# FFN weight staging, deferred evacuation of the sevenfold down projection, and wait times in the norm chains

A Trainium2 kernel in Tile, reviewed for correctness before it was run.

## The reference

~~~python
import math
import jax, jax.numpy as jnp
from jax import lax
import numpy as np
D_MODEL = 1024
BATCH = 1
SEQ = 512
DEPTH = 2
D_FF = 2816
EPS = 1e-6
FOURIER_GROUPS = 8
FOURIER_GROUP_DIM = 128
FOURIER_WIDTH = FOURIER_GROUPS * FOURIER_GROUP_DIM
DIL_PAIRS = ((128, 1), (512, 4), (2048, 16))
DIL_HEADS_PER_GROUP = 2
DIL_HEAD_DIM = 64
DIL_HEADS = DIL_HEADS_PER_GROUP * len(DIL_PAIRS)
DIL_WIDTH = DIL_HEADS * DIL_HEAD_DIM
DIL_OUT_WIDTH = DIL_HEADS_PER_GROUP * DIL_HEAD_DIM
DIFF_HEADS = 4
DIFF_HEAD_DIM = 64
DIFF_QK_WIDTH = DIFF_HEADS * 2 * DIFF_HEAD_DIM
DIFF_V_DIM = 2 * DIFF_HEAD_DIM
DIFF_V_WIDTH = DIFF_HEADS * DIFF_V_DIM
SUBLN_EPS = 1e-5
Q_BLOCK = 128
IN_WIDTH = FOURIER_WIDTH + 3 * DIL_WIDTH + 2 * DIFF_QK_WIDTH + DIFF_V_WIDTH
N_BRANCHES = 3
NUM_BUCKETS = 32
MAX_DISTANCE = 1024
N_BIAS_HEADS = DIL_HEADS + DIFF_HEADS
NEG_INF = -1e30
kernel_name = "hybrid_gated_fourier_dilated_diff_encoder"
def rmsnorm(x, g, eps=EPS):
    xf = x.astype(jnp.float32)
    y = xf * lax.rsqrt(jnp.mean(xf * xf, axis=-1, keepdims=True) + eps)
    return (y * g.astype(jnp.float32)).astype(x.dtype)
def swiglu(h, w_gate, w_up, w_down):
    return (jax.nn.silu(h @ w_gate) * (h @ w_up)) @ w_down
def rel_bucket(rel):
    half = NUM_BUCKETS // 2
    max_exact = half // 2
    ret = jnp.where(rel > 0, half, 0)
    n = jnp.abs(rel)
    nf = jnp.maximum(n, 1).astype(jnp.float32)
    large = max_exact + (jnp.log(nf / max_exact) / math.log(MAX_DISTANCE / max_exact)
                         * (half - max_exact)).astype(jnp.int32)
    large = jnp.minimum(large, half - 1)
    return ret + jnp.where(n < max_exact, n, large)
def fourier_mix(a):
    Bsz, S, _ = a.shape
    ag = a.astype(jnp.float32).reshape(Bsz, S, FOURIER_GROUPS, FOURIER_GROUP_DIM)
    y = jnp.fft.fftn(ag, axes=(1, 3), norm="ortho").real
    return y.reshape(Bsz, S, FOURIER_WIDTH).astype(a.dtype)
def dilated_window_attention(q, k, v, bias_cols, window, dil):
    Bsz, S, H, dh = q.shape
    radius = window // (2 * dil)
    blk = radius
    L = S // dil
    nb = -(-L // blk)
    Lp = nb * blk
    def to_sub(t):
        t = t.reshape(Bsz, L, dil, H, dh).transpose(0, 2, 3, 1, 4)
        return jnp.pad(t, ((0, 0), (0, 0), (0, 0), (0, Lp - L), (0, 0)))
    def windows(t):
        tp = jnp.pad(to_sub(t), ((0, 0), (0, 0), (0, 0), (blk, blk), (0, 0)))
        tp = tp.reshape(Bsz, dil, H, nb + 2, blk, dh)
        return jnp.concatenate([tp[:, :, :, :-2], tp[:, :, :, 1:-1], tp[:, :, :, 2:]], axis=4)
    qs = to_sub(q).reshape(Bsz, dil, H, nb, blk, dh).astype(jnp.float32)
    kw = windows(k).astype(jnp.float32)
    vw = windows(v).astype(jnp.float32)
    i = jnp.arange(blk)[:, None]
    m = jnp.arange(3 * blk)[None, :]
    rel_t = m - blk - i
    bias = bias_cols[rel_bucket(rel_t * dil)].astype(jnp.float32)
    bias = jnp.transpose(bias, (2, 0, 1))
    tk = (jnp.arange(nb)[:, None, None] - 1) * blk + m[None]
    valid = (jnp.abs(rel_t) <= radius)[None] & (tk >= 0) & (tk < L)
    logits = jnp.einsum('bdhjqc,bdhjkc->bdhjqk', qs, kw) * (dh ** -0.5)
    logits = logits + bias[None, None, :, None]
    logits = jnp.where(valid, logits, NEG_INF)
    lse = jax.nn.logsumexp(logits, axis=-1)
    p = jnp.exp(logits - lse[..., None])
    o = jnp.einsum('bdhjqk,bdhjkc->bdhjqc', p, vw)
    o = o.reshape(Bsz, dil, H, Lp, dh)[:, :, :, :L].transpose(0, 3, 1, 2, 4).reshape(Bsz, S, H, dh)
    lse = lse.reshape(Bsz, dil, H, Lp)[:, :, :, :L].transpose(0, 3, 1, 2).reshape(Bsz, S, H)
    return o, lse
def dilated_mixture(qb, kb, vb, rel_bias):
    Bsz, S, _ = qb.shape
    q = qb.reshape(Bsz, S, DIL_HEADS, DIL_HEAD_DIM)
    k = kb.reshape(Bsz, S, DIL_HEADS, DIL_HEAD_DIM)
    v = vb.reshape(Bsz, S, DIL_HEADS, DIL_HEAD_DIM)
    outs, lses = [], []
    for g, (window, dil) in enumerate(DIL_PAIRS):
        hs = slice(g * DIL_HEADS_PER_GROUP, (g + 1) * DIL_HEADS_PER_GROUP)
        o, lse = dilated_window_attention(q[:, :, hs], k[:, :, hs], v[:, :, hs],
                                          rel_bias[:, hs], window, dil)
        outs.append(o)
        lses.append(lse)
    o = jnp.stack(outs, axis=0)
    w = jax.nn.softmax(jnp.stack(lses, axis=0), axis=0)
    y = jnp.sum(w[..., None] * o, axis=0)
    return y.reshape(Bsz, S, DIL_OUT_WIDTH).astype(qb.dtype)
def diff_attention(qc, kc, vc, bias_cols, lam, subln_g, lam_init):
    Bsz, S, _ = qc.shape
    H, dh = DIFF_HEADS, DIFF_HEAD_DIM
    nq = S // Q_BLOCK
    qb = qc.reshape(Bsz, nq, Q_BLOCK, H, 2, dh).transpose(1, 0, 2, 3, 4, 5).astype(jnp.float32)
    kf = kc.reshape(Bsz, S, H, 2, dh).astype(jnp.float32)
    vf = vc.reshape(Bsz, S, H, DIFF_V_DIM).astype(jnp.float32)
    kpos = jnp.arange(S)
    scale = dh ** -0.5
    def one_block(args):
        j, qj = args
        qpos = j * Q_BLOCK + jnp.arange(Q_BLOCK)
        bias = bias_cols[rel_bucket(kpos[None, :] - qpos[:, None])].astype(jnp.float32)
        bias = jnp.transpose(bias, (2, 0, 1))
        logits = jnp.einsum('bqhmc,bkhmc->bhmqk', qj, kf) * scale + bias[None, :, None]
        p = jax.nn.softmax(logits, axis=-1)
        a = p[:, :, 0] - lam * p[:, :, 1]
        return jnp.einsum('bhqk,bkhe->bqhe', a, vf)
    o = lax.map(one_block, (jnp.arange(nq), qb))
    o = o.transpose(1, 0, 2, 3, 4).reshape(Bsz, S, H, DIFF_V_DIM)
    o = rmsnorm(o, subln_g, SUBLN_EPS) * (1.0 - lam_init)
    return o.reshape(Bsz, S, DIFF_V_WIDTH).astype(qc.dtype)
def setup_inputs(seed: int = 0) -> dict:
    key = jax.random.key(seed)
    ks = jax.random.split(key, 26)
    def nrm(k, shape, fan_in):
        return jax.random.normal(k, shape, jnp.float32) * (fan_in ** -0.5)
    def gain(k, shape):
        return 1.0 + 0.05 * jax.random.normal(k, shape, jnp.float32)
    L = DEPTH
    return {
        "x": jax.random.normal(ks[0], (BATCH, SEQ, D_MODEL), jnp.float32),
        "g_ffn1": gain(ks[1], (L, D_MODEL)),
        "w_ffn1_gate": nrm(ks[2], (L, D_MODEL, D_FF), D_MODEL),
        "w_ffn1_up": nrm(ks[3], (L, D_MODEL, D_FF), D_MODEL),
        "w_ffn1_down": nrm(ks[4], (L, D_FF, D_MODEL), D_FF),
        "g_mix": gain(ks[5], (L, D_MODEL)),
        "w_in": nrm(ks[6], (L, D_MODEL, IN_WIDTH), D_MODEL),
        "w_gate": nrm(ks[7], (L, D_MODEL, N_BRANCHES * D_MODEL), D_MODEL),
        "b_gate": 0.02 * jax.random.normal(ks[8], (L, N_BRANCHES * D_MODEL), jnp.float32),
        "w_br_a": nrm(ks[9], (L, FOURIER_WIDTH, D_MODEL), FOURIER_WIDTH),
        "w_br_b": nrm(ks[10], (L, DIL_OUT_WIDTH, D_MODEL), DIL_OUT_WIDTH),
        "w_br_c": nrm(ks[11], (L, DIFF_V_WIDTH, D_MODEL), DIFF_V_WIDTH),
        "w_out": nrm(ks[12], (L, D_MODEL, D_MODEL), D_MODEL),
        "lam_q1": 0.1 * jax.random.normal(ks[13], (L, DIFF_HEAD_DIM), jnp.float32),
        "lam_k1": 0.1 * jax.random.normal(ks[14], (L, DIFF_HEAD_DIM), jnp.float32),
        "lam_q2": 0.1 * jax.random.normal(ks[15], (L, DIFF_HEAD_DIM), jnp.float32),
        "lam_k2": 0.1 * jax.random.normal(ks[16], (L, DIFF_HEAD_DIM), jnp.float32),
        "subln_g": gain(ks[17], (L, DIFF_V_DIM)),
        "rel_bias": 0.5 * jax.random.normal(ks[18], (NUM_BUCKETS, N_BIAS_HEADS), jnp.float32),
        "g_ffn2": gain(ks[19], (L, D_MODEL)),
        "w_ffn2_gate": nrm(ks[20], (L, D_MODEL, D_FF), D_MODEL),
        "w_ffn2_up": nrm(ks[21], (L, D_MODEL, D_FF), D_MODEL),
        "w_ffn2_down": nrm(ks[22], (L, D_FF, D_MODEL), D_FF),
        "g_final": gain(ks[23], (D_MODEL,)),
    }
def reference(x, g_ffn1, w_ffn1_gate, w_ffn1_up, w_ffn1_down, g_mix, w_in, w_gate, b_gate,
              w_br_a, w_br_b, w_br_c, w_out, lam_q1, lam_k1, lam_q2, lam_k2, subln_g,
              rel_bias, g_ffn2, w_ffn2_gate, w_ffn2_up, w_ffn2_down, g_final):
    Bsz, S, D = x.shape
    c0 = FOURIER_WIDTH
    c1 = c0 + DIL_WIDTH
    c2 = c1 + DIL_WIDTH
    c3 = c2 + DIL_WIDTH
    c4 = c3 + DIFF_QK_WIDTH
    c5 = c4 + DIFF_QK_WIDTH
    for l in range(DEPTH):
        x = x + 0.5 * swiglu(rmsnorm(x, g_ffn1[l]), w_ffn1_gate[l], w_ffn1_up[l], w_ffn1_down[l])
        u = rmsnorm(x, g_mix[l])
        p = u @ w_in[l]
        a_in = p[..., :c0]
        qb, kb, vb = p[..., c0:c1], p[..., c1:c2], p[..., c2:c3]
        qc, kc, vc = p[..., c3:c4], p[..., c4:c5], p[..., c5:]
        y_a = fourier_mix(a_in) @ w_br_a[l]
        y_b = dilated_mixture(qb, kb, vb, rel_bias[:, :DIL_HEADS]) @ w_br_b[l]
        lam_init = 0.8 - 0.6 * math.exp(-0.3 * l)
        lam = (jnp.exp(jnp.sum(lam_q1[l].astype(jnp.float32) * lam_k1[l].astype(jnp.float32)))
               - jnp.exp(jnp.sum(lam_q2[l].astype(jnp.float32) * lam_k2[l].astype(jnp.float32)))
               + lam_init)
        y_c = diff_attention(qc, kc, vc, rel_bias[:, DIL_HEADS:], lam, subln_g[l], lam_init) @ w_br_c[l]
        gates = jax.nn.sigmoid(u @ w_gate[l] + b_gate[l]).reshape(Bsz, S, N_BRANCHES, D)
        merged = gates[:, :, 0] * y_a + gates[:, :, 1] * y_b + gates[:, :, 2] * y_c
        x = x + merged @ w_out[l]
        x = x + 0.5 * swiglu(rmsnorm(x, g_ffn2[l]), w_ffn2_gate[l], w_ffn2_up[l], w_ffn2_down[l])
    return rmsnorm(x, g_final)
_drawn_inputs = setup_inputs
def setup_inputs(seed=0):
    import zlib
    import numpy as np
    out = dict(_drawn_inputs(seed))
    spreads = {}
    factors = {'b_gate': 8.0, 'lam_q1': 3.32, 'lam_k1': 2.879, 'lam_q2': 3.246, 'lam_k2': 3.84}
    for name, (base, spread) in spreads.items():
        noise = np.random.default_rng([zlib.crc32(name.encode()), seed]).standard_normal(out[name].shape)
        drawn = base * np.exp(spread * noise) if base else spread * noise
        out[name] = __import__('jax').numpy.asarray(drawn.astype(out[name].dtype))
    for name, factor in factors.items():
        out[name] = (out[name] * factor).astype(out[name].dtype)
    return out
~~~

## The kernel before

This version passed the check below.

Parts that the change does not touch are left out, as marked.

~~~python
import math
from collections import deque
from contextlib import ExitStack
import numpy as np
import concourse.bass as bass
import concourse.tile as tile
from concourse import mybir
from concourse._compat import with_exitstack
F32 = mybir.dt.float32
F32R = mybir.dt.float32r
AF = mybir.ActivationFunctionType
ALU = mybir.AluOpType
P = 128
S = 512
D = 1024
KD = D // P
DFF = 2816
NF = DFF // P
DEPTH = 2
NTB = S // P
EPS = 1e-6
SUBLN_EPS = 1e-5
NDIL = 2
NDIFF = 4
UNITS_IN_FLIGHT = 4
GATES_AHEAD = 4
HEAD_US = 6.0
BUCKETS = 32
MAXDIST = 1024
NEG = -1e30
FGROUPS = ((0, 12), (12, 22))
OH_DIFF, OH_D1, OH_D4, OH_D16, OH_N = 0, 1024, 2048, 2304, 2560
def _bucket(rel):
    half = BUCKETS // 2
    exact = half // 2
    n = np.abs(rel)
    nf = np.maximum(n, 1).astype(np.float32)
    large = exact + (
        np.log(nf / np.float32(exact)) / np.float32(math.log(MAXDIST / exact)) * np.float32(half - exact)
    ).astype(np.int32)
    large = np.minimum(large, half - 1)
    return np.where(rel > 0, half, 0) + np.where(n < exact, n, large)
def _onehot():
    oh = np.zeros((BUCKETS + 1, OH_N), np.float32)
    def put(col, rel, valid):
        if valid:
            oh[int(_bucket(np.array(rel))), col] = 1.0
        else:
            oh[BUCKETS, col] = 1.0
    for i in range(1023):
# ... lines 51 to 56 left out
def _dft():
    c = np.arange(P)
    th = 2 * np.pi * (np.outer(c, c) % P) / P
    chan = np.concatenate([np.cos(th), np.sin(th)], 1) / 256
    n = np.arange(256)
    j = np.arange(P)
    pos = []
    for par in (0, 1):
        ph = 2 * np.pi * (np.outer(n, 2 * j + par) % S) / S
        co, si = np.cos(ph), np.sin(ph)
        if par == 0:
            si[:, 0] = np.cos(np.pi * n)
        t = np.concatenate([co, si], 1) * (1 - 2 * par)
        pos.append(t.reshape(2, P, 256).transpose(1, 0, 2).reshape(P, 512))
    return chan.astype(np.float32), np.stack(pos).astype(np.float32)
class Estimate:
    def __init__(self):
        self.time = self.ready = 0.0
    def pe(self, us):
        self.time += us
        self.ready = self.time + 0.1
    def engine(self, raw, fixed, each):
        return _Engine(self, raw, fixed, each)
class _Engine:
    def __init__(self, est, raw, fixed, each):
        self.est, self.raw, self.fixed, self.each, self.free = est, raw, fixed, each, 0.0
    def __getattr__(self, name):
        call = getattr(self.raw, name)
        def issue(out, *args, **kwargs):
            n = 1
# ... lines 87 to 93 left out
def encoder_kernel(ctx: ExitStack, tc: tile.TileContext, I: dict, out: bass.AP):
    nc = tc.nc
    T = nc.tensor
    cpool = ctx.enter_context(tc.tile_pool(name="consts", bufs=1))
    xpool = ctx.enter_context(tc.tile_pool(name="x", bufs=1))
    pairs = ctx.enter_context(tc.tile_pool(name="pairs", bufs=21))
    xspool = ctx.enter_context(tc.tile_pool(name="xs", bufs=KD))
    wpool = ctx.enter_context(tc.tile_pool(name="w", bufs=3))
    tpool = ctx.enter_context(tc.tile_pool(name="t", bufs=6))
    npool = ctx.enter_context(tc.tile_pool(name="n", bufs=1))
    spool = ctx.enter_context(tc.tile_pool(name="s", bufs=4))
    psum = ctx.enter_context(tc.tile_pool(name="ps", bufs=8, space=bass.MemoryType.PSUM))
    dram = ctx.enter_context(tc.tile_pool(name="dr", bufs=1, space=bass.MemoryType.DRAM))
    est = Estimate()
    V, A = est.engine(nc.vector, 0.07, 1.04e-3), est.engine(nc.scalar, 0.2, 0.83e-3)
    G = est.engine(nc.gpsimd, 0.2, 2.4e-3)
    uid = [0]
    def nm(s):
        uid[0] += 1
        return f"{s}{uid[0]}"
    def pair(dtype=F32R, shape=(2, 512)):
        return pairs.tile([P, *shape], dtype, tag="pair", name=nm("pr"))
    def xpair():
        return xspool.tile([P, 2, 512], F32R, tag="xs", name=nm("xs"))
    def tmp():
        return tpool.tile([P, 512], F32, tag="t", name=nm("t"))
    def tma():
        return tpool.tile([P, 512], F32, tag="ta", name=nm("ta"), bufs=7)
    def acc():
        return psum.tile([P, 512], F32, tag="acc", name=nm("acc"))
    def small(n, tag):
        return spool.tile([P, n], F32, tag=tag, name=nm(tag))
    def f(ap):
        return ap.bitcast(F32)
    def split(hi, lo, src):
        A.activation(hi, src, AF.Copy)
        V.tensor_tensor(lo, src, f(hi), op=ALU.subtract)
    def mm(ps, w, xx, start, stop, us):
        T.matmul(ps, w, xx, start=start, stop=stop)
        est.pe(us)
    def mm3(ps, w, xx, start, stop, us=0.216):
        mm(ps, w[1], xx[0], start, False, us)
        mm(ps, w[0], xx[1], False, False, us)
        mm(ps, w[0], xx[0], False, stop, us)
    class Op:
        def __init__(self, src, nb, body, sums=False):
            self.src, self.nb, self.body, self.sums = src, nb, body, sums
            self.w, self.done, self.at = None, False, 0.0
        def parts(self, n):
            hi = wpool.tile([P, 896], F32R, tag="whi", name=nm("whi"), bufs=5)
            lo = wpool.tile([P, 896], F32R, tag="wlo", name=nm("wlo"), bufs=4)
            return hi[:, :n], lo[:, :n]
        def load(self, cuts=1):
            n = self.nb * P
            raw = wpool.tile([P, 1792], F32, tag="raw", name=nm("raw"), bufs=2)
            if self.sums:
                q, m = n // 4, self.nb // 4
                w12 = wpool.tile([P, 256], F32, tag="w12", name=nm("w12"), bufs=2)[:, :q]
                nc.sync.dma_start(w12, self.src[:, :q])
                nc.sync.dma_start(raw[:, :3 * q], self.src[:, q:])
                yield
                r = raw[:, :7 * q].rearrange("p (s q) -> p s q", s=7)
                V.tensor_tensor(r[:, 3:5], r[:, 0:3:2], w12.unsqueeze(1).to_broadcast([P, 2, q]), op=ALU.add)
                V.tensor_tensor(r[:, 5], r[:, 3], r[:, 2], op=ALU.add)
                V.tensor_tensor(r[:, 6], r[:, 5], r[:, 1], op=ALU.add)
                self.w = []
                for i in range(m):
                    hl_ = [t.rearrange("p (s c) -> p s c", s=7) for t in self.parts(896)]
                    split(*hl_, r[:, :, i * P:(i + 1) * P])
                    self.w.append(hl_)
                yield
                return
            for c in range(cuts):
                cs = slice(n * c // cuts, n * (c + 1) // cuts)
                nc.sync.dma_start(raw[:, cs], self.src[:, cs])
                yield
            per = (self.nb + 1) // 2 * P
            self.w = []
            for a in range(0, n, per):
                e = min(n, a + per)
                hi, lo = self.parts(e - a)
                self.w.append((hi, lo))
                some = max(1, cuts // 2)
                for c in range(some):
                    cs = slice((e - a) * c // some, (e - a) * (c + 1) // some)
                    split(hi[:, cs], lo[:, cs], raw[:, a:e][:, cs])
                    if cuts > 1:
                        yield
            yield
        def weights(self):
            if self.w is None:
                deque(self.load(), 0)
            return self.w
    ops = deque()
    chains = []
    running = [None]
    def push(src, nb, body, sums=False):
        op = Op(src, nb, body, sums)
        ops.append(op)
        return op
    def spawn(gen, at=0.0):
        c = [at, gen]
        chains.append(c)
        return c
    def advance(c):
        est.ready = c[0]
        try:
            wait = next(c[1])
            c[0] = est.ready + wait
        except StopIteration:
            chains.remove(c)
    def fill():
        if running[0] is None:
            if not ops:
                return False
            op = ops.popleft()
            w = op.weights()
            if ops:
                est.ready = 0.0
                ops[0].weights()
            running[0] = (op, op.body(w))
        op, gen = running[0]
        if next(gen, False) is False:
            op.done, op.at = True, est.ready
            running[0] = None
        return True
    def step():
        ready = [c for c in chains if c[0] <= est.time]
        if ready:
            advance(min(ready, key=lambda c: c[0]))
        elif not fill():
            est.time = min(c[0] for c in chains)
    def until(op):
        while not op.done:
            step()
    def drain():
        while ops or running[0]:
            step()
    def finish(c):
        while c in chains:
            advance(c)
    def run(gens, inflight, at=0.0):
        gens = deque(gens)
        active = []
        while gens or active:
            active = [c for c in active if c in chains]
            if gens and len(active) < inflight:
                active.append(spawn(gens.popleft(), max(at, est.time)))
            elif active:
                step()
# ... lines 244 to 249 left out
    def project(ps, w, xs, k0=0, first=True, last=True):
        for k in range(len(xs)):
            mm3(ps, wk(w, k0 + k), xs[k], first and k == 0, last and k == len(xs) - 1)
            yield
    def seven(te, to, share):
        sh, sl, a = pair(), pair(), pair()
        if not share:
            share.append(pair())
            b = share[0][:, 0]
        else:
            b = share.pop()[:, 1]
        sh, sl, a = (t.rearrange("p a (b c) -> p (a b) c", b=2) for t in (sh, sl, a))
# ... lines 262 to 277 left out
    SEVEN = ((0, 0), (5, 5), (4, 3), (3, 4), (2, 6), (6, 2), (1, 1))
    def sevenfold(po, w, xs, first, last):
        for m, (ww, xx) in enumerate(zip(w, xs)):
            for i, (wi, xi) in enumerate(SEVEN):
                mm3(po[i // 2][:, i % 2 * 256:i % 2 * 256 + 256], (ww[0][:, wi], ww[1][:, wi]), xx[xi],
                    first and m == 0 and i % 2 == 0, last and m == len(xs) - 1 and (i % 2 == 1 or i == 6), 0.12)
                if i % 2:
                    yield
    vecs = cpool.tile([P, I["vecs"].shape[1]], F32, name="vecs")
    nc.sync.dma_start(vecs, I["vecs"])
    x = xpool.tile([P, KD, S], F32, name="x")
    ident = cpool.tile([P, P], F32, name="ident")
    ones = cpool.tile([P, 1], F32, name="ones")
    V.memset(ones, 1.0)
    ones_r = cpool.tile([P, P], F32R, name="ones_r")
    V.tensor_copy(ones_r, ones.to_broadcast([P, P]))
    mhalf = cpool.tile([P, 4], F32, name="mhalf")
    V.memset(mhalf, -0.5)
    halfb = cpool.tile([P, DEPTH * 24], F32, name="halfb")
    cosf = cpool.tile([P, P], F32, name="cosf")
    VEC_G, VEC_B, VEC_SUB = 0, (3 * DEPTH + 1) * KD, (3 * DEPTH + 1) * KD + DEPTH * 24
# ... lines 299 to 305 left out
    def rstd(ss, n, scale, eps, tag):
        v = small(4, tag + "v")
        V.tensor_scalar(v[:, :n], ss[:, :n], scale, eps, op0=ALU.mult, op1=ALU.add)
        r = small(4, tag + "r")
        G.tensor_tensor(r[:, :n], v[:, :n], mhalf[:, :n], op=ALU.pow)
        return r[:, :n]
    def diagonals(cols):
        n = cols.shape[1]
        ch = spool.tile([P, 4], F32R, tag="ch", name=nm("ch"))
        cl = small(4, "cl")
        split(ch[:, :n], cl[:, :n], cols)
        dg = pair()
        for i, c in enumerate((f(ch), cl)):
            V.tensor_tensor(dg[:, i, :n * P].rearrange("p (c q) -> p c q", c=n),
                            ident.unsqueeze(1).to_broadcast([P, n, P]),
                            c[:, :n].unsqueeze(2).to_broadcast([P, n, P]), op=ALU.mult)
        return dg
    def bcast(dg, n=NTB):
# ... lines 324 to 327 left out
    class Norm:
        def __init__(self, i):
            self.i, self.xs = i, [None] * KD
            self.n = 0
            self.chain = self.rows = None
            self.late = deque()
        def pairs(self, k):
            p = xpair()
            A.activation(p[:, 0], x[:, k, :], AF.Copy, scale=gain(self.i, k))
            V.scalar_tensor_tensor(p[:, 1], x[:, k, :], gain(self.i, k), f(p[:, 0]),
                                   op0=ALU.mult, op1=ALU.subtract)
            self.xs[k] = hl(p)
        def square(self, k):
            if self.n == 0:
                self.sum = npool.tile([P, 512], F32, tag="sum", name=nm("sum"))
                A.activation(self.sum, x[:, k, :], AF.Square)
            else:
                sq = tmp()
                A.activation(sq, x[:, k, :], AF.Square)
                V.tensor_add(self.sum, self.sum, sq)
            self.n += 1
            if self.n == KD:
                self.chain = spawn(self.stats(), est.ready)
        def stats(self):
            self.cols = rstd_cols(self.sum, 1.0 / D, EPS, "nr")
            yield 1.2
            dg = diagonals(self.cols)
            yield 0.1
            ps = bcast(dg)
            self.rows = npool.tile([P, 512], F32, tag="rows", name=nm("rows"))
            A.activation(self.rows, ps, AF.Copy)
        def block(self, k):
            self.pairs(k)
            self.square(k)
        def ready(self):
            finish(self.chain)
        def flush(self):
            while self.late:
                self.late.popleft()()
        def then(self, act):
            def wait():
                while self.rows is None:
                    yield 0.2
                self.flush()
            if self.rows is not None and not self.late:
                act()
                return
            self.late.append(act)
            if len(self.late) == 1:
                spawn(wait(), est.time)
            elif len(self.late) == 3:
                self.ready()
                self.flush()
    class LastNorm:
        def __init__(self):
            self.sum = [None, None]
        def block(self, k, half):
# ... lines 385 to 388 left out
            if k == 0:
                self.sum[half] = npool.tile([P, 256], F32, tag="sum", name=nm("sum"))
                V.tensor_copy(self.sum[half], sq[:, :256])
            elif k < KD - 1:
                V.tensor_add(self.sum[half], self.sum[half], sq[:, :256])
            else:
                spawn(self.finish(half, (self.sum[half], sq)), est.ready)
        def finish(self, half, parts):
            ss = acc()
            for c in range(2):
                for i, sq in enumerate(parts):
                    mm(ss[:, c:c + 1], sq[:, c * P:(c + 1) * P], ones, i == 0, i == 1, 0.21)
            dg = diagonals(rstd(ss, 2, 1.0 / D, EPS, "nr"))
            yield 1.2
            ps = bcast(dg, 2)
            for k in range(KD):
                o = tmp()
                V.tensor_mul(o[:, :256], x[:, k, half * 256:half * 256 + 256], ps[:, :256])
                nc.sync.dma_start(out[k * P:(k + 1) * P, half * 256:half * 256 + 256], o[:, :256])
            yield 0.0
    def ffn(l, which, norm, nxt):
        wg, wu, wd = (I[f"w_ffn{which}_{n}"][l] for n in ("gate", "up", "down"))
        wq = I[f"w_ffn{which}_quad"][l]
        hs = [None] * NF
        last = isinstance(nxt, LastNorm)
        forms = [not (last and j >= FGROUPS[1][0]) for j in range(NF)]
        share = []
        def tile_ops(j):
            pg = []
            def gate(w):
                pg.append(acc())
                yield from project(pg[0], w, norm.xs)
            def up(w):
                pu = acc()
                yield from project(pu, w, norm.xs)
                def act():
# ... lines 425 to 431 left out
                    if not forms[j]:
                        h = pair()
                        split(h[:, 0], h[:, 1], b)
                        hs[j] = hl(h)
                    else:
                        hs[j] = b
                        e = j - j % 2
                        if hs[e] is not None and hs[e + 1] is not None:
                            hs[e] = seven(hs[e], hs[e + 1], share)
                norm.then(act)
            push(wg[j], KD, gate)
            push(wu[j], KD, up)
        def down_ops(o, f0, f1, half=None):
            mid = (f0 + f1 + 1) // 2
            po = []
            cs = slice(0, 512) if half is None else slice(half * 256, half * 256 + 256)
            us = 0.216 if half is None else 0.108
            def part(a0, a1):
                def body(w):
                    if a0 == f0:
                        po.append(acc())
                    for k in range(a0, a1):
                        mm3(po[0][:, cs], wk(w, k - a0), [t[:, cs] for t in hs[k]], k == f0, k == f1 - 1, us)
                        yield
                    if a1 == f1:
                        V.scalar_tensor_tensor(x[:, o, cs], po[0][:, cs], 0.5, x[:, o, cs],
                                               op0=ALU.mult, op1=ALU.add)
                        if half is not None:
                            nxt.block(o, half)
                        elif f1 == NF:
                            nxt.block(o)
                push(wd[o][:, a0 * P:a1 * P], a1 - a0, body)
            part(f0, mid)
            part(mid, f1)
        def quad_ops(o, f0, f1):
            po = []
            def part(a0, a1):
                def body(w):
                    if a0 == f0:
                        po.extend(acc() for _ in range(4))
                    yield from sevenfold(po, w, [hs[k] for k in range(a0, a1, 2)], a0 == f0, a1 == f1)
                    if a1 == f1:
                        combine(po, o)
                        if f1 == NF:
                            nxt.block(o)
                            nxt.block(o + 1)
                push(wq[o // 2][:, a0 * 256:a1 * 256], 2 * (a1 - a0), body, True)
            for a0 in range(f0, f1, 4):
                part(a0, min(a0 + 4, f1))
        def combine(po, o):
            p1, p6, p7, p5, p3, p4, p2 = (po[i // 2][:, i % 2 * 256:i % 2 * 256 + 256] for i in range(7))
            h1, vu, c2, c1 = tmp()[:, :256], tmp(), tmp(), tmp()
            v, u = vu[:, :256], vu[:, 256:]
            A.activation(h1, p1, AF.Copy, scale=0.5)
            V.scalar_tensor_tensor(v, p6, 0.5, h1, op0=ALU.mult, op1=ALU.subtract)
            V.scalar_tensor_tensor(u, p7, 0.5, v, op0=ALU.mult, op1=ALU.add)
            V.scalar_tensor_tensor(c2.rearrange("p (t c) -> p t c", t=2),
                                   p5.unsqueeze(1).to_broadcast([P, 2, 256]), 0.5,
                                   vu.rearrange("p (t c) -> p t c", t=2), op0=ALU.mult, op1=ALU.add)
            V.scalar_tensor_tensor(c2[:, :256], p3, 0.5, c2[:, :256], op0=ALU.mult, op1=ALU.add)
            V.tensor_add(x[:, o + 1, :], x[:, o + 1, :], c2)
            V.scalar_tensor_tensor(c1[:, 256:], p4, 0.5, u, op0=ALU.mult, op1=ALU.subtract)
            V.scalar_tensor_tensor(c1[:, :256], p2, 0.5, h1, op0=ALU.mult, op1=ALU.add)
            V.tensor_add(x[:, o, :], x[:, o, :], c1)
        for f0, f1 in FGROUPS:
            for j in range(f0, f1):
                tile_ops(j)
            if forms[f0]:
                for o in range(0, KD, 2):
                    quad_ops(o, f0, f1)
            else:
                for half in (0, 1):
                    for o in range(KD):
                        down_ops(o, f0, f1, half)
    skewed = []
    def bias_tables():
        rel = cpool.tile([BUCKETS + 1, 10], F32, name="rel")
        V.memset(rel[BUCKETS:BUCKETS + 1, :], NEG)
        nc.sync.dma_start(rel[:BUCKETS, :], I["rel_bias"])
        vecd = dram.tile([10, OH_N], F32, name="vecd")
        for c in range(OH_N // 512):
            oh = tma()
            nc.sync.dma_start(oh[:BUCKETS + 1, :], I["c_onehot"][:, c * 512:(c + 1) * 512])
            yield 6.0
            ps = acc()
            mm(ps[:10, :], rel, oh[:BUCKETS + 1, :], True, True, 0.86)
            tb = tma()
            V.tensor_copy(tb[:10, :], ps[:10, :])
            nc.sync.dma_start(vecd[:, c * 512:(c + 1) * 512], tb[:10, :])
        for head in range(10):
            c0, n, step_, pitch = (
                (OH_D1, 1023, 4, 1536), (OH_D4, 255, 1, 384), (OH_D16, 255, 1, 384)
            )[head // 2] if head < 6 else (OH_DIFF, 1023, 1, 1152)
            sk = dram.tile([P, pitch], F32, name=f"skew{head}")
            nc.sync.dma_start(
                bass.AP(tensor=sk.tensor, offset=sk.offset, ap=[[pitch + step_, P], [1, n]]),
                bass.AP(tensor=vecd.tensor, offset=vecd.offset + head * OH_N + c0, ap=[[0, P], [1, n]]))
            skewed.append(sk)
            yield 3.0
    def toeplitz(dst, head, base, n):
        nc.sync.dma_start(dst, skewed[head][:, base:base + n])
    def token_major(l, norm, name, n, evict):
        ps = []
# ... lines 535 to 552 left out
    def feature_tile(l, norm, t, scale, use):
        def body(w):
# ... lines 555 to 558 left out
            if scale is None:
                V.tensor_mul(o, ps, norm.rows)
            else:
                V.scalar_tensor_tensor(o, ps, scale, norm.rows, op0=ALU.mult, op1=ALU.mult)
            use(o)
        return push(I["w_in"][l][t], KD, body)
    HALF = (slice(0, 64), slice(64, 128))
    def stack_query(view, q2, src):
        for m in range(2):
            own, other = HALF[m], HALF[1 - m]
            A.activation(view(q2[own, m]), src[own], AF.Copy)
            V.tensor_tensor(view(q2[other, m]), src[own], view(f(q2[own, m])), op=ALU.subtract)
    kzs = deque()
    for i in range(2):
        kz = cpool.tile([P, 2, 512], F32R, name=f"kz{i}")
        for m in range(2):
            nc.gpsimd.memset(f(kz[HALF[1 - m], m]), 0.0)
        kzs.append(kz)
    def stack_key(src):
        kz = kzs[0]
        kzs.rotate(1)
# ... lines 580 to 652 left out
    def dilated_inputs(l, norm):
        d = {}
        def values(ps):
# ... lines 656 to 661 left out
            vd = dram.tile([S, 256], F32, name=nm("vd"))
# ... lines 663 to 693 left out
    def dilated_bias(s):
# ... lines 695 to 698 left out
        return b0
    def dilated_unit(d, po, s, r, bias):
        q0, k0, q12, k12, v0, v12 = (d[n] for n in ("q0", "k0", "q12", "k12", "v0", "v12"))
        sl = slice(s * 64, s * 64 + 64)
# ... lines 703 to 739 left out
    def diff_inputs(l, norm):
        lam_init = 0.8 - 0.6 * math.exp(-0.3 * l)
        d = {"vc": [], "y": [None] * NDIFF}
        lq = tma()
        nc.sync.dma_start(lq[:, :256], bass.AP(tensor=I["lam"].tensor, offset=I["lam"].offset + l * 256,
                                               ap=[[0, P], [1, 256]]))
        e2 = small(2, "e2")
        lt = tma()
        for i in range(2):
            V.tensor_tensor_reduce(lt[:, :64], lq[:, 128 * i:128 * i + 64], lq[:, 128 * i + 64:128 * i + 128],
                                   1.0, 0.0, ALU.mult, ALU.add, e2[:, i:i + 1])
        A.activation(e2, e2, AF.Exp)
        nlam = d["nlam"] = small(1, "nlam")
        V.scalar_tensor_tensor(nlam, e2[:, 1:2], -lam_init, e2[:, 0:1], op0=ALU.add, op1=ALU.subtract)
        gs = d["gs"] = small(1, "gs")
        V.tensor_scalar(gs, vecs[:, VEC_SUB + l:VEC_SUB + l + 1], 1.0 - lam_init, None, op0=ALU.mult)
        def values(ps):
            for tb in range(NTB):
# ... lines 758 to 760 left out
                V.scalar_tensor_tensor(t[:, 1], ps[tb], r, f(t[:, 0]), op0=ALU.mult, op1=ALU.subtract)
                d["vc"].append(t)
        token_major(l, norm, "w_vc", 512, values)
        return d
    def diff_qk(l, norm, d, h):
        def keep(name):
            def use(t):
                if name == "q":
# ... lines 769 to 771 left out
                    stack_query(lambda ap: ap, d[name, h], t)
                else:
                    d[name, h] = stack_key(t)
            return use
        feature_tile(l, norm, 6 + h, 0.125, keep("q"))
        return feature_tile(l, norm, 10 + h, None, keep("k"))
    def diff_unit(d, h, b, hd):
        while not d["qk", h].done:
            yield 0.2
        est.ready = max(est.ready, d["qk", h].at)
        yield 0.0
        if "po" not in hd:
            hd["po"] = acc()
        bias, po, qp, kp = d["bias", h], hd["po"], d["q", h], d["k", h]
        bb, b2 = b // 2, b % 2
        bs = slice(b * P, (b + 1) * P)
        es = []
        z = small(2, "z2")
        for m in range(2):
# ... lines 791 to 793 left out
            mx = small(1, "mx")
            V.tensor_tensor_reduce(e, lg, bias[:, 384 - b * P:896 - b * P], -1.0, 3e38, ALU.add, ALU.min, mx)
            A.activation(e, e, AF.Exp, bias=mx, scale=-1.0, accum_out=z[:, m:m + 1])
            es.append(e)
        yield 0.1
        V.reciprocal(z, z)
        V.tensor_mul(z[:, 1:2], z[:, 1:2], d["nlam"])
        V.tensor_scalar(es[0], es[0], z[:, 0:1], None, op0=ALU.mult)
        V.scalar_tensor_tensor(es[0], es[1], z[:, 1:2], es[0], op0=ALU.mult, op1=ALU.add)
        yield 0.1
        if b2 == 0:
# ... lines 805 to 807 left out
        for c in range(NTB):
            T.transpose(tr[:, c * P:(c + 1) * P], es[0][:, c * P:(c + 1) * P], ident)
            est.pe(0.216)
        dst = slice(b2 * P, (b2 + 1) * P)
        tr3 = tr.rearrange("p (c q) -> p c q", c=NTB)
        A.activation(ah[:, :, dst], tr3, AF.Copy)
        V.tensor_tensor(al[:, :, dst], tr3, f(ah[:, :, dst]), op=ALU.subtract)
        hd["done"] = hd.get("done", 0) + 1
        if b2 == 0:
            return
        yield 0.1
        while hd["done"] < 2 * bb + 2:
            yield 0.5
        for c in range(NTB):
            hs = slice(h * P, (h + 1) * P)
            mm3(po[:, bb * 256:(bb + 1) * 256], (d["vc"][c][:, 0, hs], d["vc"][c][:, 1, hs]),
                (ah[:, c, :], al[:, c, :]), c == 0, c == NTB - 1, 0.108)
        if bb == 1:
            d["ln", h] = spawn(diff_norm(d, h, po), est.ready)
    def diff_norm(d, h, po):
        sq = tma()
        A.activation(sq, po, AF.Square)
        yield 0.1
        cols = rstd_cols(sq, 1.0 / P, SUBLN_EPS, "sr")
        yield 0.8
        dg = diagonals(cols)
        yield 0.1
        rb = bcast(dg)
        rs = tma()
        A.activation(rs, rb, AF.Copy)
        o = tma()
        V.scalar_tensor_tensor(o, po, d["gs"], rs, op0=ALU.mult, op1=ALU.mult)
        y = pair()
        split(y[:, 0], y[:, 1], o)
        d["y"][h] = hl(y)
    def gate(l, norm, b, o, use):
        def body(w):
            ps = acc()
            yield from project(ps, w, norm.xs)
            norm.ready()
            t = tmp()
            V.tensor_mul(t, ps, norm.rows)
            c = l * 24 + b * KD + o
            A.activation(t, t, AF.Tanh, bias=halfb[:, c:c + 1], scale=0.5)
            use(t)
        return push(I["w_gate"][l][b * KD + o], KD, body)
    def branch(src, nb, ys, use):
        def body(w):
            ps = acc()
            yield from project(ps, w, ys())
            use(ps)
        return push(src, nb, body)
    def mix(l, norm, nxt):
        chan, pos = fourier_tables()
        eos = [([], []), ([], [])]
# ... lines 863 to 877 left out
        def gated(t, y, out):
            V.scalar_tensor_tensor(out, t, 1.0, y, op0=ALU.add, op1=ALU.mult)
        def hold(b, o):
            return lambda t: ts[b].__setitem__(o, t)
        def keep(o):
# ... lines 883 to 887 left out
            return use
        def add(o):
            def use(y):
                t = ts[1][o]
# ... lines 892 to 897 left out
        c["qk", 0] = diff_qk(l, norm, c, 0)
        po = acc()
        bias = {}
        run([dilated_unit(dd, po, s, r, bias) for s in range(2) for r in range(4)], 2)
        yb = pair()
        A.activation(by4(yb[:, 0]), po.rearrange("p (r u) -> p r u", r=4), AF.Copy)
        V.tensor_tensor(by4(yb[:, 1]), po.rearrange("p (r u) -> p r u", r=4), by4(f(yb[:, 0])), op=ALU.subtract)
        until(c["qk", 0])
        o = 0
        for h in range(1, NDIFF + 1):
            if h < NDIFF:
                c["qk", h] = diff_qk(l, norm, c, h)
            for _ in range(2):
                gate(l, norm, 0, o, lambda t, o=o: gated(t, m[o], m[o]))
                gate(l, norm, 1, o, hold(1, o))
                branch(I["w_br_b"][l][o], 1, lambda: [hl(yb)], add(o))
                o += 1
        for o in range(GATES_AHEAD):
# ... lines 916 to 919 left out
        def merge(o):
            def use(y):
# ... lines 922 to 924 left out
                mp = pair()
                split(mp[:, 0], mp[:, 1], t)
                merged[o] = hl(mp)
            return use
# ... lines 929 to 936 left out
        def out_op(o):
            def body(w):
                ps = acc()
                yield from project(ps, w, merged)
                V.scalar_tensor_tensor(x[:, o, :], ps, 0.5, x[:, o, :], op0=ALU.mult, op1=ALU.add)
                nxt.block(o)
            push(I["w_out"][l][o], KD, body)
        for o in range(KD):
            out_op(o)
    norm, nxt = Norm(0), Norm(1)
    ffn(0, 1, norm, nxt)
    first = ops[0].load(4)
    for k in range(KD):
        if k % 2 == 0:
            next(first)
        nc.sync.dma_start(x[:, k, :], I["xT"][:, k, :])
    second = ops[1].load()
    next(second)
# ... lines 955 to 964 left out
    spawn(squares(), est.time)
    nc.sync.dma_start(ident, I["c_ident"])
    nc.sync.dma_start(cosf, I["c_chan"][:, :P])
    V.tensor_scalar(halfb, vecs[:, VEC_B:VEC_B + DEPTH * 24], 0.5, None, op0=ALU.mult)
    tables = spawn(bias_tables(), 40.0)
    for l in range(DEPTH):
        if l:
            ffn(l, 1, norm, nxt)
        drain()
        finish(tables)
        norm, nxt = nxt, Norm(3 * l + 2)
        mix(l, norm, nxt)
        norm, nxt = nxt, Norm(3 * l + 3) if l + 1 < DEPTH else LastNorm()
        ffn(l, 2, norm, nxt)
        drain()
        norm, nxt = nxt, Norm(3 * l + 4) if l + 1 < DEPTH else None
    while chains:
        step()
def _tiles(w):
    L, K, N = w.shape
    return w.reshape(L, K // P, P, N // P, P).transpose(0, 3, 2, 1, 4).reshape(L, N // P, P, K)
def _quads(w):
    L, K, N = w.shape
    b = w.reshape(L, K // 256, 2, P, N // 256, 2, P).transpose(0, 4, 3, 1, 2, 5, 6)
    q = np.stack([b[..., 0, 1, :], b[..., 0, 0, :], b[..., 1, 0, :], b[..., 1, 1, :]], 3)
    parts = [q[..., m:m + 2, :].reshape(L, N // 256, P, -1) for m in range(0, K // 256, 2)]
    return np.concatenate(parts, -1)
def _layout(i):
    L = DEPTH
    a = {}
    a["xT"] = i["x"][0].T.reshape(KD, P, S).transpose(1, 0, 2)
    for w in ("1", "2"):
        for n in ("gate", "up", "down"):
            a[f"w_ffn{w}_{n}"] = _tiles(i[f"w_ffn{w}_{n}"])
        a[f"w_ffn{w}_quad"] = _quads(i[f"w_ffn{w}_down"])
    wi = i["w_in"]
    a["w_in"] = _tiles(np.concatenate([wi[..., 1024:1792], wi[..., 2176:3200]], -1))
    for n, c0, c1 in (("w_a0", 0, 512), ("w_a1", 512, 1024), ("w_vb", 1792, 2176), ("w_vc", 3200, 3712)):
        w = wi[..., c0:c1]
        a[n] = w.reshape(L, 4, 2, P, c1 - c0).transpose(0, 1, 3, 2, 4).reshape(L, 4, P, 2 * (c1 - c0))
    a["w_gate"] = _tiles(i["w_gate"])
    a["w_br_a"] = _tiles(i["w_br_a"])
    a["w_br_b"] = _tiles(i["w_br_b"])
    a["w_br_c"] = _tiles(i["w_br_c"])
    a["w_out"] = _tiles(i["w_out"])
    cols = []
    for l in range(L):
        for n in ("g_ffn1", "g_mix", "g_ffn2"):
            cols.append(i[n][l].reshape(KD, P).T)
    cols.append(i["g_final"].reshape(KD, P).T)
    for l in range(L):
        cols.append(i["b_gate"][l].reshape(24, P).T)
    for l in range(L):
        cols.append(i["subln_g"][l].reshape(1, P).T)
    a["vecs"] = np.concatenate(cols, 1)
    a["lam"] = np.stack([i["lam_q1"], i["lam_k1"], i["lam_q2"], i["lam_k2"]], 1)
    a["rel_bias"] = i["rel_bias"]
    a["c_ident"] = np.eye(P, dtype=np.float32)
    a["c_onehot"] = _onehot()
    a["c_chan"], pos = _dft()
    a["c_pos"] = pos
    return {k: np.ascontiguousarray(v) for k, v in a.items()}
def kernel(**inputs):
    import concourse.bacc as bacc
    from concourse.bass_utils import run_bass_kernel_spmd
    arrays = _layout({k: np.asarray(v) for k, v in inputs.items()})
    nc = bacc.Bacc("TRN2", target_bir_lowering=False, num_devices=1, dynamic_dma_scratch_size=1024)
    aps = {
        k: nc.dram_tensor(f"in_{k}", v.shape, mybir.dt.from_np(v.dtype), kind="ExternalInput").ap()
        for k, v in arrays.items()
    }
    out = nc.dram_tensor("out_0", (D, S), F32, kind="ExternalOutput").ap()
    with tile.TileContext(nc) as tc:
        encoder_kernel(tc, aps, out)
    r = run_bass_kernel_spmd(nc, [{f"in_{k}": v for k, v in arrays.items()}], core_ids=[0])
    y = np.asarray(r.results[0]["out_0"])
    return np.ascontiguousarray(y.T).reshape(1, S, D)
~~~

## The change

The change repacks the quad weights so that each 256×256 block is one contiguous 512-column run. It stages each block in its own `raw` tile, which removes the separate `w12` tile and evens out the `raw`, `whi` and `wlo` buffers. The evacuation of a finished quad (`combine` and the next norm's blocks) goes into a `later` queue, so that the following op's weight splits reach ScalarE and VectorE first. The norm chains wait longer between their steps, so that TensorE does not stall on small vector work, and `ta` gets one more buffer.

~~~diff
--- before.py
+++ after.py
@@ -117,9 +117,9 @@
         return xspool.tile([P, 2, 512], F32R, tag="xs", name=nm("xs"))
     def tmp():
         return tpool.tile([P, 512], F32, tag="t", name=nm("t"))
     def tma():
-        return tpool.tile([P, 512], F32, tag="ta", name=nm("ta"), bufs=7)
+        return tpool.tile([P, 512], F32, tag="ta", name=nm("ta"), bufs=8)
     def acc():
         return psum.tile([P, 512], F32, tag="acc", name=nm("acc"))
     def small(n, tag):
         return spool.tile([P, n], F32, tag=tag, name=nm(tag))
@@ -139,31 +139,31 @@
         def __init__(self, src, nb, body, sums=False):
             self.src, self.nb, self.body, self.sums = src, nb, body, sums
             self.w, self.done, self.at = None, False, 0.0
         def parts(self, n):
-            hi = wpool.tile([P, 896], F32R, tag="whi", name=nm("whi"), bufs=5)
-            lo = wpool.tile([P, 896], F32R, tag="wlo", name=nm("wlo"), bufs=4)
-            return hi[:, :n], lo[:, :n]
+            return [wpool.tile([P, 896], F32R, tag=t, name=nm(t), bufs=4)[:, :n] for t in ("whi", "wlo")]
+        def raw(self):
+            return wpool.tile([P, 1024], F32, tag="raw", name=nm("raw"), bufs=4)
         def load(self, cuts=1):
             n = self.nb * P
-            raw = wpool.tile([P, 1792], F32, tag="raw", name=nm("raw"), bufs=2)
             if self.sums:
-                q, m = n // 4, self.nb // 4
-                w12 = wpool.tile([P, 256], F32, tag="w12", name=nm("w12"), bufs=2)[:, :q]
-                nc.sync.dma_start(w12, self.src[:, :q])
-                nc.sync.dma_start(raw[:, :3 * q], self.src[:, q:])
+                raws = []
+                for i in range(self.nb // 4):
+                    raws.append(self.raw().rearrange("p (s c) -> p s c", c=P))
+                    nc.sync.dma_start(raws[i][:, :4], self.src[:, i * 512:(i + 1) * 512].rearrange(
+                        "p (s c) -> p s c", c=P))
                 yield
-                r = raw[:, :7 * q].rearrange("p (s q) -> p s q", s=7)
-                V.tensor_tensor(r[:, 3:5], r[:, 0:3:2], w12.unsqueeze(1).to_broadcast([P, 2, q]), op=ALU.add)
-                V.tensor_tensor(r[:, 5], r[:, 3], r[:, 2], op=ALU.add)
-                V.tensor_tensor(r[:, 6], r[:, 5], r[:, 1], op=ALU.add)
                 self.w = []
-                for i in range(m):
-                    hl_ = [t.rearrange("p (s c) -> p s c", s=7) for t in self.parts(896)]
-                    split(*hl_, r[:, :, i * P:(i + 1) * P])
-                    self.w.append(hl_)
+                for r in raws:
+                    V.tensor_tensor(r[:, 4:6], r[:, 1:4:2], r[:, 0:1].to_broadcast([P, 2, P]), op=ALU.add)
+                    V.tensor_tensor(r[:, 6], r[:, 4], r[:, 3], op=ALU.add)
+                    V.tensor_tensor(r[:, 7], r[:, 6], r[:, 2], op=ALU.add)
+                    w = [t.rearrange("p (s c) -> p s c", s=7) for t in self.parts(896)]
+                    split(*w, r[:, 1:])
+                    self.w.append(w)
                 yield
                 return
+            raw = self.raw()
             for c in range(cuts):
                 cs = slice(n * c // cuts, n * (c + 1) // cuts)
                 nc.sync.dma_start(raw[:, cs], self.src[:, cs])
                 yield
@@ -186,8 +186,9 @@
             return self.w
     ops = deque()
     chains = []
     running = [None]
+    later = deque()
     def push(src, nb, body, sums=False):
         op = Op(src, nb, body, sums)
         ops.append(op)
         return op
@@ -210,8 +211,10 @@
             w = op.weights()
             if ops:
                 est.ready = 0.0
                 ops[0].weights()
+            while later:
+                later.popleft()()
             running[0] = (op, op.body(w))
         op, gen = running[0]
         if next(gen, False) is False:
             op.done, op.at = True, est.ready
@@ -349,11 +352,11 @@
             if self.n == KD:
                 self.chain = spawn(self.stats(), est.ready)
         def stats(self):
             self.cols = rstd_cols(self.sum, 1.0 / D, EPS, "nr")
-            yield 1.2
+            yield 2.0
             dg = diagonals(self.cols)
-            yield 0.1
+            yield 2.0
             ps = bcast(dg)
             self.rows = npool.tile([P, 512], F32, tag="rows", name=nm("rows"))
             A.activation(self.rows, ps, AF.Copy)
         def block(self, k):
@@ -470,12 +473,17 @@
                     if a0 == f0:
                         po.extend(acc() for _ in range(4))
                     yield from sevenfold(po, w, [hs[k] for k in range(a0, a1, 2)], a0 == f0, a1 == f1)
                     if a1 == f1:
-                        combine(po, o)
-                        if f1 == NF:
-                            nxt.block(o)
-                            nxt.block(o + 1)
+                        def done():
+                            combine(po, o)
+                            if f1 == NF:
+                                nxt.block(o)
+                                nxt.block(o + 1)
+                        if f1 == NF and o == KD - 2:
+                            done()
+                        else:
+                            later.append(done)
                 push(wq[o // 2][:, a0 * 256:a1 * 256], 2 * (a1 - a0), body, True)
             for a0 in range(f0, f1, 4):
                 part(a0, min(a0 + 4, f1))
         def combine(po, o):
@@ -828,11 +836,11 @@
         sq = tma()
         A.activation(sq, po, AF.Square)
         yield 0.1
         cols = rstd_cols(sq, 1.0 / P, SUBLN_EPS, "sr")
-        yield 0.8
+        yield 1.5
         dg = diagonals(cols)
-        yield 0.1
+        yield 1.0
         rb = bcast(dg)
         rs = tma()
         A.activation(rs, rb, AF.Copy)
         o = tma()
@@ -985,11 +993,10 @@
     return w.reshape(L, K // P, P, N // P, P).transpose(0, 3, 2, 1, 4).reshape(L, N // P, P, K)
 def _quads(w):
     L, K, N = w.shape
     b = w.reshape(L, K // 256, 2, P, N // 256, 2, P).transpose(0, 4, 3, 1, 2, 5, 6)
-    q = np.stack([b[..., 0, 1, :], b[..., 0, 0, :], b[..., 1, 0, :], b[..., 1, 1, :]], 3)
-    parts = [q[..., m:m + 2, :].reshape(L, N // 256, P, -1) for m in range(0, K // 256, 2)]
-    return np.concatenate(parts, -1)
+    q = np.stack([b[..., 0, 1, :], b[..., 0, 0, :], b[..., 1, 0, :], b[..., 1, 1, :]], 4)
+    return q.reshape(L, N // 256, P, 2 * K)
 def _layout(i):
     L = DEPTH
     a = {}
     a["xT"] = i["x"][0].T.reshape(KD, P, S).transpose(1, 0, 2)
~~~

## The check

The check is the build for the chip, then a run in the instruction-level simulator with its race detector on. The run must end, and the outputs must be finite and agree with the reference within bounds. The ways it can end:

A. it passes
B. a data race: two accesses to the same memory (SBUF, PSUM or DRAM) that nothing orders, a PSUM bank conflict among them
C. a semaphore race: a wait that different increments can meet, or an increment or clear that is not ordered with a wait and can change what the wait sees
D. deadlock or hang: instructions wait on each other for ever, whether the build finds the cycle, the simulator stops, or the run times out
E. NaN or inf turns up in an output or on the way
F. wrong values: finite, but they differ from the reference by more than the check allows
G. a read of memory that was never written or still holds another tile's data, or an access out of bounds
H. the build refuses the kernel: no space, an operand or instruction that the hardware rules do not allow, or a check of the builder such as low-precision accumulation
I. the chip stops the program with an error

## The review, before the run

**Weight layout.** The new `_quads` stacks on axis 4, giving (L, N/256, P, K/256, 4, P). The reshape to `2 * K` is exact, since K/256·4·128 = 2K = 5632. Pair i of an op starting at `a0` lies at column (a0/2 + i)·512, which matches `a0 * 256` plus `i * 512`.

The slots are 0 = W12, 1 = W11, 2 = W21, 3 = W22. `r[:, 1:4:2]` picks W11 and W22, so slots 4 and 5 are W11+W12 and W22+W12. Slot 6 adds W22 to slot 4, and slot 7 adds W21. `r[:, 1:]` is then the old seven entries in the old order, so `SEVEN` still fits. All eight slots are written before the split reads them.

**Staging sizes.** Non-sums ops need at most `KD * P` = 1024 columns in the shown code, which fits the new `raw`. The token-major sources are at most 2·512 wide and the split-half down ops are 5·128. Sums ops take two `raw` tiles (one for the 20–22 part), both consumed inside `load`, so four buffers cover two ops.

**`whi` 5 → 4.** The current op and the prefetched op hold at most two parts each, four in all. `wlo` already lived with four at the same count. The fifth part's splits wait only for matmuls already emitted.

**SBUF space.** In bytes per partition: `raw` +2048, `w12` −2048, `whi` −3584, `ta` +2048. The net is −1536, so the pools still fit.

**Deferred combine.** `fill` runs `later.popleft()()` after both `weights()` calls and before `op.body(w)`.
- The next quad's `po.extend(acc() for _ in range(4))` runs in the body, after `combine`. Four old and four new banks make 8 of 8, as before.
- Splits emitted ahead of `combine` wait for the previous op's matmuls, and those do not need `combine`. There is no cycle.
- If `ops` were empty, a queued `done` would stay queued until `fill` starts a later op. Only the last quad with `f1 == NF` can end the queue, and `if f1 == NF and o == KD - 2` runs it at once.
- Group 0's last quad is followed by the gate of j = 12, which flushes it. In the final FFN, group 1 uses `down_ops`, whose reads of `x` come after that flush.
- `nxt.block` for o < 6 runs at the start of the next quad. All eight blocks are therefore emitted before the next phase reads `xs`, and `square` still counts to `KD`.
- `xs` has eight slots. The old norm's last readers, the group 1 up ops, are emitted before any new `xpair()`.

**Longer waits in `stats`.** The waits total 4 µs against about 5.2 µs for one gate op (24 × 0.216). If three acts do pile up, six banks are held and `self.ready()` needs one at a time, which fits in eight. The `dg` pair is read by `bcast` before any act may write an `hs` pair. It therefore never competes with the 21 pairs that group 0 appears to fill (six times 3.5).

**Longer waits in `diff_norm`.** This place deserves the least trust. `po` and `dg` now live about a microsecond longer while other units emit pairs and banks. One way to a slot deadlock is a full pair tag, an `ah` waiting on `dg`'s slot, and the next head's `po` first written ahead of `bcast`'s bank.

An estimate of live pairs at a head boundary is about 18 to 19: four `vc`, about four for the Fourier branch, `yb`, finished `y`, query, key and bias pairs, four `ah`/`al` and one `dg`. The limit is 21. Part of that code is not shown, so the margin is not proven. Banks stay near five or six of eight. `srr`, `ch` and `cl` have four buffers for four heads. `ta` gained a slot, which only relaxes its order.

**Races and numerics.** All tiles go through Tile's dependency tracking, no semaphore is written by hand, and the additions and splits are the same operations on the same values.

Chances: A 0.87, B 0.01, C 0.01, D 0.06, E 0.01, F 0.01, G 0.01, H 0.02, I 0.00.

Forecast: A

## The result

The version passed the check. It also gave the right result on a Trainium2 chip.

## Which parts matter

Each of these was run through the same check:

- the change without its part at lines 121 to 121 (from `return tpool.tile([P, 512], F32, tag="ta", name=nm("ta"), bufs=7)`) of the kernel before: passed the check
- the change without its part at lines 143 to 166 (from `hi = wpool.tile([P, 896], F32R, tag="whi", name=nm("whi"), bufs=5)`) of the kernel before: was refused by the build ("ValueError: Not enough space for pool "s" with 2 kb per partition, max_allocated=0 in MemoryType.SB. There was 1.09375 kb per partition left /   Pool allocated at kernel.py:104 /   line 1045, in kernel: encoder_kernel(tc, aps, out)")

## Why

The version passed the check and gave the right result on the chip, so the question is what keeps each risky place right.

**Weight layout.** `_quads` and `load` changed together and must agree. Stacking on axis 4 gives (L, N/256, P, K/256, 4, P), so each 256-row pair is one run of 512 columns. `load` reads `self.src[:, i * 512:(i + 1) * 512]`, and the op starts at `a0 * 256`, which is (a0/2)·512. With slots 0 to 3 holding W12, W11, W21 and W22, `r[:, 1:4:2]` picks W11 and W22. `split(*w, r[:, 1:])` then yields the seven entries in the order that `SEVEN` indexes. Leaving the stack on axis 3, or splitting `r[:, :7]`, would give finite but wrong products. Neither slip was run.

**SBUF space.** One run decides this. Without the staging part, but with `ta` at 8, the build stopped: "Not enough space for pool "s" with 2 kb per partition", with 1.09375 kb left. The staging part adds 2048 bytes for `raw`, drops 2048 for `w12` and drops 3584 for `whi`, a saving of 3584. The extra `ta` buffer costs 2048. By that arithmetic the kernel before had 1.09375 kb spare and the new one has 2.59375 kb. The eighth `ta` buffer therefore depends on the staging part. The version with `ta` at 7 also passed, so correctness does not need that buffer.

The reverted `load` would also have read the new `_quads` order wrongly. The build refused first, so that was not run.

**Four `whi` slots.** An op uses at most two `whi` tiles. `fill` emits the splits of the op after the current one before the current body. Those splits need the slots of the op before, whose matmuls are already emitted. The holders' last readers precede the waiters in code order, so no cycle arises. A third part per op, or prefetch two ops deep, would put the splits ahead of their holders' readers (not run).

**Deferred `combine`.** In code order come the last matmuls of a quad, the prefetch splits, `later.popleft()()`, and then the next body, which for a following quad begins with `po.extend(acc() for _ in range(4))`. The splits wait on matmuls that do not need `combine`. `combine` precedes the first write of the next four banks, so the two quads together ask for at most eight `acc` banks and the old four have their readers emitted. Flushing after the next body had begun could have left new banks waiting on readers further down the code once other users held a bank (not run).

No `done` can be lost. Of the quads, only the last one of group 1 can leave `ops` empty, and `if f1 == NF and o == KD - 2` runs it at once. Without that branch, `drain()` would return with the last `x` update and two norm blocks still queued until `fill` starts a later op (not run).

**Longer yields.** The numbers in `yield 2.0` or `yield 1.5` feed the emission estimate `c[0] = est.ready + wait`. They change the order in which instructions are written and are not themselves waits on the machine. A bad value could cause a slot deadlock. Tile's tracked dependencies keep the data ordered either way. The build accepted this order.

**Not settled.** The deferral, the yields and the `_quads` change have no runs of their own. The number of live `pair` tiles at a head boundary was never measured, so the pass shows that 21 suffice but not by how much.

## On a chip

The version also gave the right result on a Trainium2 chip, which closes for that run what a simulator pass leaves open. The Trainium skill, PSUM — Partial Sum Buffer, says written-bits persist from earlier kernels. In the code, a quad's first matmul into each bank in `sevenfold` is issued with `start` set, which clears that bank's bits, and the odd half relies on that clear; the change does not alter this.

## The review in hindsight

The forecast was right. What decided it was tracing the slots of `_quads` against `r[:, 1:4:2]` and `r[:, 1:]`, and placing `later.popleft()()` between the prefetch splits and `op.body(w)`. Both closed a real suspicion by a line of code.

The SBUF paragraph was correct at a net of −1536 bytes, and the refused run agrees with its terms. It gave the terms and the sum, though it did not say that without the `whi` cut the eighth `ta` buffer would not have fitted.

The `diff_norm` paragraph was marked as the least certain and remained an estimate; the pass bears out its conclusion but not its count of 18 to 19 live pairs. It also said that `po` and `dg` live about a microsecond longer. From the yields, `dg` gains 0.9 and `po` gains 1.6.

## What to carry to other kernels

When a change moves bytes between buffers, add up every tag that grew and every tag that shrank, and note which growth depends on which cut: here one part of the change did not build without another. When a host-side layout and its on-chip reader change together, trace one block from the packed index to the operand index. When work is deferred to a queue, place the flush in code order against the next first write of the slots it frees, and find the case in which the queue would never be flushed.
